# A change to a kernel

A Trainium2 kernel in Tile. Each change is traced through the code before it is run; then its result is given, and at the end why.

## The inputs

From the reference program:

~~~python
D_MODEL = 1024
BATCH = 1
SEQ = 256
DEPTH = 2
N_MIXERS = 2
N_HEADS = 8
HEAD_DIM = D_MODEL // N_HEADS
DIFF_HALF = HEAD_DIM // 2
MOBA_BLOCK = 256
MOBA_TOPK = 3
Q_BLOCK = 128
D_FF = -(-8 * D_MODEL // (3 * 256)) * 256
N_BUCKETS = 32
MAX_EXACT = N_BUCKETS // 2
MAX_DISTANCE = 2048
N_MOBA_LAYERS = (DEPTH + 1) // 2
N_DIFF_LAYERS = DEPTH // 2
RMS_EPS = 1e-6
NEG_INF = -1e30
DEPTH_2 = 1
N_MIXERS_2 = 3
CONF_CONV_WIDTH = 31
POOL_WINDOWS = (2, 4, 8, 16)
POOL_GROUPS = len(POOL_WINDOWS)
POOL_GROUP_DIM = D_MODEL // POOL_GROUPS
SHORT_CONV_WIDTH = 3
FFN_CONV_WIDTH = 3
D_FF_2 = 2816
LN_EPS = 1e-5
N_A = (DEPTH_2 + N_MIXERS_2 - 1) // N_MIXERS_2
N_B = (DEPTH_2 + N_MIXERS_2 - 2) // N_MIXERS_2
N_C = (DEPTH_2 + N_MIXERS_2 - 3) // N_MIXERS_2
_drawn_inputs = setup_inputs
def setup_inputs(seed=0):
    out = dict(first_inputs(seed))
    for name, value in second_inputs(seed + 1).items():
        if name != "x":
            out[name + "_2"] = value
    return out
def setup_inputs(seed=0):
    import zlib
    import numpy as np
    out = dict(_drawn_inputs(seed))
    spreads = {}
    factors = {'mod_b_2': 2.814,
     'norm_pre_mix_2': 5.671,
     'norm_post_mix_2': 6.04,
     'norm_pre_ffn_2': 4.676,
     'norm_post_ffn_2': 6.213,
     'a_pw1_b_2': 8.0,
     'a_dw_b_2': 7.641,
     'a_ln_g_2': 5.156,
     'a_ln_b_2': 8.0,
     'a_pw2_b_2': 8.0,
     'f_dw_b_2': 8.0}
    for name, (base, spread) in spreads.items():
        noise = np.random.default_rng([zlib.crc32(name.encode()), seed]).standard_normal(out[name].shape)
        drawn = base * np.exp(spread * noise) if base else spread * noise
        out[name] = __import__('jax').numpy.asarray(drawn.astype(out[name].dtype))
    for name, factor in factors.items():
        out[name] = (out[name] * factor).astype(out[name].dtype)
    return out
~~~

## The kernel

This version passes the check below.

~~~python
import math
from contextlib import ExitStack
import numpy as np
import concourse.bass as bass
import concourse.tile as tile
from concourse import mybir
from concourse.masks import make_identity
from concourse._compat import with_exitstack
F32 = mybir.dt.float32
F32R = mybir.dt.float32r
AF = mybir.ActivationFunctionType
ALU = mybir.AluOpType
PSUM = bass.MemoryType.PSUM
DRAM = bass.MemoryType.DRAM
P = 128
S = 256
D = 1024
NH = 8
DH = 128
FF = 2816
NK = D // P
EPS = 1e-6
LN_EPS = 1e-5
CW = 31
N_BUCKETS = 32
MAX_DISTANCE = 2048
BIG = 1e30
DVE_TILES = 2
PE_TILES = tuple(range(DVE_TILES, D // P))
UW = S + CW
def bucket_rows():
    exact = N_BUCKETS // 2
    rel = np.maximum(255 - np.arange(384), 0)
    nf = np.maximum(rel, 1).astype(np.float32)
    large = exact + (np.log(nf / np.float32(exact)) / np.float32(math.log(MAX_DISTANCE / exact))
                     * np.float32(N_BUCKETS - exact)).astype(np.int32)
    large = np.minimum(large, N_BUCKETS - 1)
    b = np.where(rel < exact, rel, large)
    return (b[None, :] == np.arange(N_BUCKETS)[:, None]).astype(np.float32)
@with_exitstack
def net(ctx: ExitStack, tc: tile.TileContext, a, out):
    nc = tc.nc
    def pool(name, bufs, **kw):
        return ctx.enter_context(tc.tile_pool(name=name, bufs=bufs, **kw))
    one = pool("one", 1)
    rawp = pool("rawp", 4)
    hlp = pool("hlp", 8)
    coef = pool("coef", 3)
    two = pool("two", 2)
    work = pool("work", 10)
    small = pool("small", 4)
    big = pool("big", 1)
    acc = pool("acc", 4, space=PSUM)
    up = pool("up", 2, space=PSUM)
    tr = pool("tr", 2, space=PSUM)
    dram = pool("dram", 1, space=DRAM)
    spare = ["v", "oh", "ol"]
    def load(parts):
        if spare:
            raw = big.tile([P, 2048], F32, name="raw0", tag=spare.pop())
        else:
            raw = rawp.tile([P, 2048], F32, name="raw")
        for dst, src in parts(raw):
            nc.sync.dma_start(dst, src)
        return raw
    def parked(*tags):
        rooms = []
        for tag in tags:
            if tag == "q":
                for _ in range(2):
                    t = two.tile([P, 1024], F32R, name="park", tag=tag)
                    rooms.append(t)
            else:
                t = big.tile([P, 2, 1024], F32R, name="park", tag=tag)
                rooms += [t[:, 0, :], t[:, 1, :]]
        return rooms
    def split(raw, blocks=False, rooms=None):
        pieces = []
        for j in range(2):
            r = raw[:, 1024 * j:1024 * j + 1024]
            if rooms:
                h, l = rooms[2 * j], rooms[2 * j + 1]
            else:
                h = hlp.tile([P, 1024], F32R, name="h")
                l = hlp.tile([P, 1024], F32R, name="l")
            if blocks:
                r = raw.rearrange("p (k n) -> p k n", k=8)[:, :, j * P:j * P + P]
                h, l = (t.rearrange("p (k n) -> p k n", k=8) for t in (h, l))
            nc.scalar.activation(h, r, AF.Copy)
            for k in (slice(0, 4), slice(4, 8)) if blocks else (slice(0, 512), slice(512, 1024)):
                nc.vector.tensor_sub(l[:, k], r[:, k], h[:, k].bitcast(F32))
            pieces.append((h, l))
        return pieces
    def rows_unit(w, k0, c0, rooms=None):
        return split(load(lambda raw: [(
            raw.rearrange("p (k n) -> p k n", k=2),
            w[k0 * P:k0 * P + 256, c0:c0 + 1024].rearrange("(k p) n -> p k n", p=P))]), rooms=rooms)
    def cols_unit(w, cols):
        width = 256 // len(cols)
        def parts(raw):
            v = raw.rearrange("p (k n) -> p k n", k=8)
            return [(v[:, :, i * width:i * width + width],
                     w[:, c:c + width].rearrange("(k p) n -> p k n", p=P))
                    for i, c in enumerate(cols)]
        return split(load(parts), blocks=True)
    def half_unit(w, q, cols, rooms=None):
        def parts(raw):
            v = raw.rearrange("p (k n) -> p k n", k=4)
            return [(v[:, :, i * 256:i * 256 + 256],
                     w[512 * q:512 * q + 512, c:c + 256].rearrange("(k p) n -> p k n", p=P))
                    for i, c in enumerate(cols)]
        return [tuple(t.rearrange("p (k n) -> p k n", k=2) for t in hl) for hl in split(load(parts), rooms=rooms)]
    def mm3(ps, lh, ll, rh, rl, start, stop):
        nc.tensor.matmul(ps, lh, rh, start=start, stop=False, skip_group_check=True)
        nc.tensor.matmul(ps, lh, rl, start=False, stop=False, skip_group_check=True)
        nc.tensor.matmul(ps, ll, rh, start=False, stop=stop, skip_group_check=True)
    ident = one.tile([P, P], F32, name="ident")
    make_identity(nc, ident)
    ones32 = one.tile([P, 32], F32, name="ones32")
    nc.vector.memset(ones32, 1.0)
    mhalf = one.tile([P, 1], F32, name="mhalf")
    nc.gpsimd.memset(mhalf, -0.5)
    x = one.tile([P, 2, D], F32, name="x")
    def silu_vec(src, name):
        c = one.tile([P, 8], F32, name=name + "_v")
        nc.sync.dma_start(c, src.rearrange("(p k) -> p k", p=P))
        cs = one.tile([P, 8], F32, name=name + "_s")
        nc.scalar.activation(cs, c, AF.Silu)
        return cs
    c1 = silu_vec(a["c"][0], "c1")
    c2 = silu_vec(a["c_2"][0], "c2")
    def halves(t):
        return [t[:, 0:512], t[:, 512:1024]]
    def bcast(vec):
        return bass.AP(tensor=vec.tensor, offset=vec.offset, ap=[[0, P], [1, D]])
    def bcast_coef(vec):
        t = coef.tile([P, D], F32, name="coef")
        nc.sync.dma_start(t, bcast(vec))
        return t
    scratch = dram.tile([18, D], F32, name="scratch")
    bquad = one.tile([P, 256], F32, name="bquad")
    gquad = one.tile([P, 256], F32, name="gquad")
    for t in (bquad, gquad):
        nc.gpsimd.memset(t, 0.0)
    def load_quad(vec, t):
        nc.sync.dma_start(t.rearrange("(g r) n -> g r n", r=32)[:, 0, :], vec.rearrange("(g n) -> g n", g=4))
        return t
    def mod_load(w, j, r):
        return load(lambda raw: [(
            raw.rearrange("p (k n) -> p k n", k=2),
            w[:, j * D:j * D + D].rearrange("(p k) n -> p k n", k=8)[:, 2 * r:2 * r + 2, :])])
    def mod_sum(w, j, c, init=None):
        t = None
        for r in range(4):
            raw = mod_load(w, j, r)
            for kk in range(2):
                k = 2 * r + kk
                src = raw[:, 1024 * kk:1024 * kk + 1024]
                if k == 0:
                    t = one.tile([P, D], F32, name="gemv")
                if k == 0 and init is None:
                    nc.vector.tensor_scalar(t, src, c[:, 0:1], None, op0=ALU.mult)
                else:
                    nc.vector.scalar_tensor_tensor(t, src, c[:, k:k + 1], t if k else init, op0=ALU.mult, op1=ALU.add)
            yield t if r == 3 else None
    def mod_finish(ps, b, j, g, slot):
        bq = load_quad(b[j * D:j * D + D], bquad)
        row = work.tile([P, 256], F32, name="row", tag="w")
        nc.vector.tensor_add(row, ps, bq)
        if g is not None:
            gq = load_quad(g, gquad)
            if j % 3 == 1:
                nc.vector.scalar_tensor_tensor(row, row, 1.0, gq, op0=ALU.add, op1=ALU.mult)
            else:
                nc.vector.tensor_mul(row, row, gq)
        nc.sync.dma_start(scratch[slot].rearrange("(g n) -> g n", g=4),
                          row.rearrange("(g r) n -> g r n", r=32)[:, 0, :])
    jobs = []
    for layer in range(3):
        if layer < 2:
            w, b, c = a["ada_w"][layer], a["ada_b"][layer], c1
            gains = [a["norm_g"][layer, i] for i in range(4)]
        else:
            w, b, c = a["mod_w_2"][0], a["mod_b_2"][0], c2
            gains = [a[n][0] for n in ("norm_pre_mix_2", "norm_post_mix_2", "norm_pre_ffn_2", "norm_post_ffn_2")]
        g_of = {0: None, 1: gains[0], 2: gains[1], 3: None, 4: gains[2], 5: gains[3]}
        for j in (1, 0, 2, 4, 3, 5):
            jobs.append((w, b, j, g_of[j], layer * 6 + j, c))
    done = set()
    def background():
        for w, b, j, g, slot, c in jobs[2:]:
            for t in mod_sum(w, j, c):
                if t is not None:
                    ps = tr.tile([P, 512], F32, name="tr")
                    for q in range(4):
                        nc.tensor.matmul(ps[32 * q:32 * q + 32, 0:256], ones32, t[:, 256 * q:256 * q + 256],
                                         start=True, stop=True, tile_position=(0, 32 * q), skip_group_check=True)
                    mod_finish(ps[:, 0:256], b, j, g, slot)
                    done.add(slot)
                yield
    bg = background()
    plan = {"left": 0, "slots": 0}
    def bg_plan(steps, slots):
        plan.update(left=steps, slots=slots)
    def bg_step():
        if plan["slots"] <= 0:
            return
        n = -(-plan["left"] // plan["slots"])
        plan["slots"] -= 1
        plan["left"] -= n
        for _ in range(n):
            next(bg, None)
    def fetch(layer, j):
        slot = layer * 6 + j
        while slot not in done:
            next(bg)
        return bcast_coef(scratch[slot])
    def first_coefs():
        ones = one.tile([1, P], F32, name="ones")
        nc.vector.memset(ones, 1.0)
        banks = [[acc.tile([P, 512], F32, name="acc") for _ in range(2)] for _ in range(2)]
        gains = [up.tile([P, 512], F32, name="up") for _ in range(2)]
        rows = [two.tile([1, D], F32, name="brow", tag="q") for _ in range(2)]
        grow = two.tile([1, D], F32, name="grow", tag="kk")
        def spread(ps, row, stop):
            for n in range(2):
                nc.tensor.matmul(ps[n], ones, row[:, 512 * n:512 * n + 512], start=True, stop=stop)
        def products(i):
            w, b, j, g, slot, c = jobs[i]
            for r in range(4):
                raw = mod_load(w, j, r)
                if i == r == 0:
                    for m in range(2):
                        nc.sync.dma_start(rows[m], b[None, jobs[m][2] * D:jobs[m][2] * D + D])
                    nc.sync.dma_start(grow, g[None, :])
                if r == 0:
                    spread(banks[i], rows[i], False)
                if i == 0 and r == 3:
                    for h in range(2):
                        nc.sync.dma_start(x[:, h, :], a["x"][0, h * P:h * P + P, :])
                for kk in range(2):
                    k = 2 * r + kk
                    for n in range(2):
                        c0 = 1024 * kk + 512 * n
                        nc.tensor.matmul(banks[i][n], c[:, k:k + 1].to_broadcast([P, P]), raw[:, c0:c0 + 512],
                                         start=False, stop=k == 7)
        products(0)
        spread(gains, grow, True)
        gain = coef.tile([P, D], F32, name="coef")
        A = coef.tile([P, D], F32, name="coef")
        for n in range(2):
            sl = slice(512 * n, 512 * n + 512)
            nc.scalar.activation(gain[:, sl], gains[n], AF.Copy)
            nc.vector.scalar_tensor_tensor(A[:, sl], banks[0][n], 1.0, gain[:, sl], op0=ALU.add, op1=ALU.mult)
        products(1)
        return halves(A), banks[1]
    nb = big.tile([P, NH, S], F32, name="nb")
    def bias_tiles():
        tab = two.tile([N_BUCKETS, NH], F32, name="tab", tag="kk")
        nc.sync.dma_start(tab, a["rel_bias"])
        hot = two.tile([N_BUCKETS, 384], F32, name="hot", tag="kk")
        nc.sync.dma_start(hot, a["hot"])
        ps = tr.tile([P, 512], F32, name="tr")
        nc.tensor.matmul(ps[:NH, 0:384], tab, hot, start=True, stop=True)
        u = two.tile([NH, 384], F32, name="urow", tag="kk")
        nc.vector.tensor_scalar(u, ps[:NH, 0:384], -1.0, None, op0=ALU.mult)
        nc.vector.memset(u[:, 256:384], BIG)
        d = dram.tile([NH, 384], F32, name="biasrows")
        nc.sync.dma_start(d, u)
        flip = work.tile([P, P], F32, name="flip", tag="w")
        nc.sync.dma_start(flip, a["flip"])
        for i in range(NH // 2):
            t = two.tile([P, 2, S], F32, name="toep", tag="kk")
            nc.sync.dma_start(t, bass.AP(tensor=d.tensor, offset=d.offset + 768 * i, ap=[[1, P], [384, 2], [1, S]]))
            ps = tr.tile([P, 512], F32, name="tr")
            nc.tensor.matmul(ps, flip, t.rearrange("p h n -> p (h n)"), start=True, stop=True)
            nc.scalar.activation(nb[:, 2 * i:2 * i + 2, :].rearrange("p h n -> p (h n)"), ps, AF.Copy)
    lam_init = 0.8 - 0.6 * math.exp(-0.3 * 1)
    nlam = one.tile([P, 1], F32, name="nlam")
    def lam_col():
        v = a["diff_lambda"][0]
        t = two.tile([P, 4, 64], F32, name="lamv", tag="kk")
        nc.sync.dma_start(t, bass.AP(tensor=v.tensor, offset=v.offset, ap=[[0, P], [64, 4], [1, 64]]))
        e = small.tile([P, 2], F32, name="lame")
        j = two.tile([P, 64], F32, name="lamj", tag="kk")
        for i in range(2):
            nc.vector.scalar_tensor_tensor(j, t[:, 2 * i, :], 1.0, t[:, 2 * i + 1, :], op0=ALU.mult, op1=ALU.mult,
                                           accum_out=e[:, i:i + 1])
        ex = small.tile([P, 2], F32, name="lamx")
        nc.scalar.activation(ex, e, AF.Exp)
        df = small.tile([P, 1], F32, name="lamd")
        nc.vector.tensor_sub(df, ex[:, 1:2], ex[:, 0:1])
        nc.vector.tensor_scalar(nlam, df, -lam_init, None, op0=ALU.add)
    vcol = one.tile([P, 41], F32, name="vcol")
    fcol = one.tile([P, 4, 44], F32, name="fcol")
    dcol = one.tile([P, DVE_TILES, CW], F32, name="dcol")
    def columns():
        r1 = two.tile([41, P], F32, name="rowsa", tag="kk")
        at = 0
        for v, n in ((a["a_pw1_b_2"][0], 16), (a["a_dw_b_2"][0], 8), (a["a_ln_g_2"][0], 8),
                     (a["a_ln_b_2"][0], 8), (a["diff_subln_g"][0], 1)):
            nc.sync.dma_start(r1[at:at + n, :], v.rearrange("(k p) -> k p", p=P))
            at += n
        ps = tr.tile([P, 512], F32, name="tr")
        nc.tensor.transpose(ps[:, :41], r1, ident[:41, :41])
        nc.vector.tensor_copy(vcol, ps[:, :41])
        nc.vector.tensor_scalar(vcol[:, 40:41], vcol[:, 40:41], 1.0 - lam_init, None, op0=ALU.mult)
        for i in range(4):
            rf = two.tile([44, P], F32, name="rowsf", tag="kk")
            v = a["f_dw_b_2"][0] if i == 3 else a["f_dw_w_2"][0, i]
            nc.sync.dma_start(rf, v.rearrange("(k p) -> k p", p=P))
            ps = tr.tile([P, 512], F32, name="tr")
            nc.tensor.transpose(ps[:, :44], rf, ident[:44, :44])
            nc.vector.tensor_copy(fcol[:, i, :], ps[:, :44])
        rd = two.tile([CW, DVE_TILES * P], F32, name="rowsd", tag="kk")
        nc.sync.dma_start(rd, a["a_dw_w_2"][0, :, 0:DVE_TILES * P])
        ps = tr.tile([P, 512], F32, name="tr")
        for t in range(DVE_TILES):
            nc.tensor.transpose(ps[:, t * CW:t * CW + CW], rd[:, t * P:t * P + P], ident[:CW, :CW])
        nc.vector.tensor_copy(dcol.rearrange("p t k -> p (t k)"), ps[:, :DVE_TILES * CW])
    sel = one.tile([P, 32], F32, name="sel")
    taps = one.tile([P, 8, 32], F32, name="taps")
    conv_lhs = {}
    def conv_taps():
        w = a["a_dw_w_2"][0]
        for j in range(4):
            rows = slice(32 * j, 32 * j + 32)
            nc.vector.tensor_copy(sel[rows, :], ident[rows, rows])
        for i in range(2):
            r = work.tile([P, 4, 32], F32, name="tapr", tag="w")
            if i == 1:
                nc.vector.memset(r[96:128, 3, :], 0.0)
            for q in range(4):
                m = 4 * i + q
                n = min(4, CW - 4 * m)
                nc.sync.dma_start(r[32 * q:32 * q + 32, 0:n, :],
                                  bass.AP(tensor=w.tensor, offset=w.offset + 4 * m * D, ap=[[32, 32], [D, n], [1, 32]]))
            ps = tr.tile([P, 512], F32, name="tr")
            nc.tensor.transpose(ps[:, 0:P], r.rearrange("p j c -> p (j c)"), ident)
            nc.vector.tensor_copy(taps[:, 4 * i:4 * i + 4, :].rearrange("p m t -> p (m t)"), ps[:, 0:P])
    def conv_weights(ts):
        for t in ts:
            i = PE_TILES.index(t)
            if i < 4:
                if i % 2 == 0:
                    base = big.tile([P, 2, 8, 4, 32], F32, name="dwl", tag=("oh", "ol")[i // 2])
                d = base[:, i % 2]
            elif i == 4:
                d = one.tile([P, 8, 4, 32], F32, name="dwl4", tag="gemv")
            else:
                d = coef.tile([P, 8, 4, 32], F32, name="dwl5", tag="coef")
            for m in range(8):
                nc.vector.tensor_tensor(d[:, m], taps[:, m, 4 * t:4 * t + 4].unsqueeze(2).to_broadcast([P, 4, 32]),
                                        sel[:, None, :].to_broadcast([P, 4, 32]), op=ALU.mult)
            conv_lhs[t] = d
    b_pw1, b_dw, ln_g, ln_b, subg = (vcol[:, i:j] for i, j in ((0, 16), (16, 24), (24, 32), (32, 40), (40, 41)))
    def squares(ss, i, src):
        junk = one.tile([P, 512], mybir.dt.bfloat16, name="junk")
        nc.scalar.activation(junk, src, AF.Square, scale=1.0 / 32, accum_out=ss[:, i:i + 1])
    def rstd_of(ss):
        v = small.tile([P, 1], F32, name="var")
        nc.gpsimd.tensor_scalar(v, ss[:, 0:1], ss[:, 1:2], EPS, op0=ALU.add, op1=ALU.add)
        r = small.tile([P, 1], F32, name="rstd")
        nc.gpsimd.tensor_tensor(r, v, mhalf, op=ALU.pow)
        return r
    def scaled(src, by):
        ss = small.tile([P, 2], F32, name="ss")
        ts = []
        for n in range(2):
            squares(ss, n, src[n])
            t = two.tile([P, 512], F32, name="hn")
            nc.vector.tensor_mul(t, src[n], by[n])
            ts.append(t)
        return ts, rstd_of(ss)
    def residual(h, ys, gate):
        ts, r = scaled(ys, halves(gate))
        for n in range(2):
            sl = slice(512 * n, 512 * n + 512)
            nc.vector.scalar_tensor_tensor(x[:, h, sl], ts[n], r, x[:, h, sl], op0=ALU.mult, op1=ALU.add)
    def new_T(name):
        th = big.tile([P, NK, S], F32R, name=name + "h")
        tl = big.tile([P, NK, S], F32R, name=name + "l")
        return th, tl
    def norm_T(h, scale, shift, T):
        ts, r = scaled(halves(x[:, h, :]), scale)
        for n, t in enumerate(ts):
            nc.vector.scalar_tensor_tensor(t, t, r, shift[n], op0=ALU.mult, op1=ALU.add)
        for n, t in enumerate(ts):
            ps = tr.tile([P, 512], F32, name="tr")
            for q in range(4):
                nc.tensor.transpose(ps[:, q * P:q * P + P], t[:, q * P:q * P + P], ident)
            v = ps.rearrange("p (k n) -> p k n", k=4)
            dst = [u[:, 4 * n:4 * n + 4, h * P:h * P + P] for u in T]
            nc.scalar.activation(dst[0], v, AF.Copy)
            nc.vector.tensor_sub(dst[1], v, dst[0].bitcast(F32))
    def tok(T, k, h):
        return [t[:, k, h * P:h * P + P] for t in T]
    def rows_matmul(ps, T, unit, k0, h, nk, ns=(0, 1)):
        last = k0 + 2 == nk
        order = [(i, n) for n in ns for i in range(2)] if last else [(i, n) for i in range(2) for n in ns]
        for i, n in order:
            lh, ll = tok(T, k0 + i, h)
            wh, wl = unit[i]
            sl = slice(512 * n, 512 * n + 512)
            mm3(ps[n], lh, ll, wh[:, sl], wl[:, sl], k0 + i == 0, k0 + i == nk - 1)
    def project(T, w, c0, tags=(), between=None, early=0):
        ps = [[acc.tile([P, 512], F32, name="acc") for _ in range(2)] for _ in range(2)]
        units = []
        for u in range(4):
            units.append(rows_unit(w, 2 * u, c0, parked(*tags) if u == 0 else None))
            bg_step()
            if u == 3:
                for e in range(early):
                    rows_matmul(ps[1], T, units[e], 2 * e, 1, NK)
                    between(3 + e)
            rows_matmul(ps[0], T, units[u], 2 * u, 0, NK)
            if between and u < 3:
                between(u)
        yield 0, ps[0]
        for n in range(2):
            for u in range(early, 4):
                rows_matmul(ps[1], T, units[u], 2 * u, 1, NK, (n,))
        yield 1, ps[1]
    def cols_matmul(ps, T, unit, between=None):
        for b, (wh, wl) in enumerate(unit):
            for k in range(NK):
                mm3(ps[:, b, :], wh[:, k, :], wl[:, k, :], T[0][:, k, :], T[1][:, k, :], k == 0, k == NK - 1)
            if between:
                between()
    def lead(T, w, cols, count):
        units, tiles = [], []
        def half(j, h):
            ps = up.tile([P, 512], F32, name="up")
            for i, (wh, wl) in enumerate(units[j]):
                for kk in range(2):
                    k = 2 * i + kk
                    lh, ll = tok(T, k, h)
                    mm3(ps, lh, ll, wh[:, kk, :], wl[:, kk, :], k == 0, k == NK - 1)
            nc.scalar.activation(tiles[j][:, h, :], ps, AF.Copy)
        for j in range(count):
            units.append([pc for q in range(2) for pc in half_unit(
                w, q, [c + 256 * j for c in cols], parked("v", "nb") if j == q == 0 else None)])
            t = two.tile([P, 2, 512], F32, name="led", tag="q")
            tiles.append(t)
            half(j, 0)
        for j in range(count):
            half(j, 1)
            for b in range(2):
                ps = tr.tile([P, 512], F32, name="tr")
                for i in range(2):
                    for h in range(2):
                        c0 = 256 * i + 128 * b
                        nc.tensor.transpose(ps[:, 256 * i + 128 * h:256 * i + 128 * h + 128],
                                            tiles[j][:, h, c0:c0 + 128], ident)
                yield ps.rearrange("p (b n) -> p b n", b=2)
    def col_blocks(T, w, cols, n, count=2):
        yield from lead(T, w, cols, count)
        for t in range(2 * count, n):
            ps = up.tile([P, 512], F32, name="up")
            pv = ps.rearrange("p (b n) -> p b n", b=2)
            cols_matmul(pv, T, cols_unit(w, [c + t * P for c in cols]))
            yield pv
    def block(diff, h, blk, q, kk, v, T):
        nk = P * (blk + 1)
        qs = slice(blk * P, blk * P + P)
        vs = slice(h * DH, h * DH + DH)
        nc2 = 2 if diff else 1
        ps = up.tile([P, 512], F32, name="up")
        mn = small.tile([P, 2], F32, name="mn")
        sm = small.tile([P, 2], F32, name="sm")
        e = []
        for c in range(nc2):
            sc = slice(c * nk, c * nk + nk)
            nc.tensor.matmul(ps[:, sc], q[:, c, qs] if diff else q[:, qs], kk[:, 0:nk], start=True, stop=True)
        for c in range(nc2):
            sc = slice(c * nk, c * nk + nk)
            s = work.tile([P, nk], F32, name="sc", tag="w")
            nc.vector.tensor_tensor_reduce(out=s, in0=ps[:, sc], in1=nb[:, h, S - nk:], scale=1.0, scalar=3.0e38,
                                           op0=ALU.add, op1=ALU.min, accum_out=mn[:, c:c + 1])
            nc.scalar.activation(s, s, AF.Exp, bias=mn[:, c:c + 1], scale=-1.0, accum_out=sm[:, c:c + 1])
            e.append(s)
        r = small.tile([P, 2], F32, name="rs")
        nc.vector.reciprocal(r[:, 0:nc2], sm[:, 0:nc2])
        if diff:
            rl = small.tile([P, 1], F32, name="rl")
            nc.vector.tensor_mul(rl, r[:, 1:2], nlam)
            nc.vector.tensor_scalar(e[1], e[1], rl, None, op0=ALU.mult)
            nc.vector.scalar_tensor_tensor(e[0], e[0], r[:, 0:1], e[1], op0=ALU.mult, op1=ALU.add)
        else:
            nc.vector.tensor_scalar(e[0], e[0], r[:, 0:1], None, op0=ALU.mult)
        yield
        pt = tr.tile([P, 512], F32, name="tr")
        for i in range(blk + 1):
            nc.tensor.transpose(pt[:, i * P:i * P + P], e[0][:, i * P:i * P + P], ident)
        et = work.tile([P, nk], F32, name="et", tag="w")
        nc.scalar.activation(et, pt[:, 0:nk], AF.Copy)
        po = up.tile([P, 512], F32, name="up")
        for i in range(blk + 1):
            lr = (v[:, i, vs], et[:, i * P:i * P + P])
            nc.tensor.matmul(po[:, 0:P], *(lr[::-1] if diff else lr), start=i == 0, stop=i == blk)
        if not diff:
            nc.scalar.activation(T[0][:, h, qs], po[:, 0:P], AF.Copy)
            nc.vector.tensor_sub(T[1][:, h, qs], po[:, 0:P], T[0][:, h, qs].bitcast(F32))
            return
        ss = small.tile([P, 1], F32, name="oss")
        junk = one.tile([P, 512], mybir.dt.bfloat16, name="junk")
        nc.scalar.activation(junk[:, 0:128], po[:, 0:P], AF.Square, accum_out=ss)
        var = small.tile([P, 1], F32, name="ovar")
        nc.gpsimd.tensor_scalar(var, ss, 1.0 / DH, EPS, op0=ALU.mult, op1=ALU.add)
        r = small.tile([P, 1], F32, name="orstd")
        nc.gpsimd.tensor_tensor(r, var, mhalf, op=ALU.pow)
        o = work.tile([P, P], F32, name="on", tag="w")
        nc.vector.tensor_scalar(o, po[:, 0:P], r, None, op0=ALU.mult)
        yield
        pn = tr.tile([P, 512], F32, name="tr")
        nc.tensor.transpose(pn[:, 0:P], o, ident)
        nc.scalar.activation(T[0][:, h, qs], pn[:, 0:P], AF.Identity, scale=subg)
        nc.vector.scalar_tensor_tensor(T[1][:, h, qs], pn[:, 0:P], subg, T[0][:, h, qs].bitcast(F32),
                                       op0=ALU.mult, op1=ALU.subtract)
    def attention(diff, T, w_qkv, w_o, first):
        v = big.tile([P, 2, D], F32, name="v")
        for h, ps in project(T, w_qkv, 2 * D, ("oh", "ol")):
            for n in range(2):
                nc.scalar.activation(v[:, h, 512 * n:512 * n + 512], ps[n], AF.Copy)
        O = new_T("o")
        pairs = []
        flight, waiting = [], []
        def advance(new=None):
            if new is not None:
                flight.append(new)
            for g in flight[::-1] if new is None else [new] + flight[-2::-1]:
                if next(g, flight) is flight:
                    flight.remove(g)
        def heads(i):
            q, kk = pairs[i]
            for blk in range(2):
                for hh in range(2):
                    waiting.append(lambda hh=hh, blk=blk: block(diff, 2 * i + hh, blk, q[:, hh], kk[:, hh], v, O))
        def step():
            if waiting:
                advance(waiting.pop(0)())
            elif flight:
                advance()
        for i in range(4):
            pq = acc.tile([P, 512], F32, name="acc")
            cols_matmul(pq.rearrange("p (b n) -> p b n", b=2), T, cols_unit(w_qkv, [256 * i]), step)
            bg_step()
            pv = pq.rearrange("p (b n) -> p b n", b=2)
            if diff:
                q = two.tile([P, 2, 2, S], F32, name="q")
                nc.gpsimd.memset(q[64:128, :, 0, :], 0.0)
                nc.gpsimd.memset(q[0:64, :, 1, :], 0.0)
                for cc in range(2):
                    rows = slice(64 * cc, 64 * cc + 64)
                    nc.scalar.activation(q[rows, :, cc, :], pv[rows], AF.Copy, scale=-64.0 ** -0.5)
            else:
                q = two.tile([P, 2, S], F32, name="q")
                nc.scalar.activation(q, pv, AF.Copy, scale=-float(DH) ** -0.5)
            pk = acc.tile([P, 512], F32, name="acc")
            cols_matmul(pk.rearrange("p (b n) -> p b n", b=2), T, cols_unit(w_qkv, [D + 256 * i]), step)
            bg_step()
            kk = two.tile([P, 2, S], F32, name="kk")
            nc.scalar.activation(kk, pk.rearrange("p (b n) -> p b n", b=2), AF.Copy)
            pairs.append((q, kk))
            heads(i)
        step()
        def between(u):
            step()
            while u == 3 and (waiting or flight):
                step()
        yield from project(O, w_o, 0, (), between, 1)
    def swiglu(T, w_in, w_out, hooks):
        NCH = FF // 256
        LAG = 2
        ups, hid, downs = {}, {}, {}
        banks = [[acc.tile([P, 512], F32, name="acc") for _ in range(2)] for _ in range(2)]
        def up_load(j):
            ups[j] = [pc for q in range(2) for pc in half_unit(w_in, q, [256 * j, FF + 256 * j],
                                                               parked("v", "q") if j == q == 0 else None)]
        def up_half(j, h):
            ps = up.tile([P, 512], F32, name="up")
            for i, (wh, wl) in enumerate(ups[j]):
                for kk in range(2):
                    k = 2 * i + kk
                    lh, ll = tok(T, k, h)
                    mm3(ps, lh, ll, wh[:, kk, :], wl[:, kk, :], k == 0, k == NK - 1)
            g = work.tile([P, 256], F32, name="sg", tag="w")
            nc.scalar.activation(g, ps[:, 0:256], AF.Silu)
            m = work.tile([P, 256], F32, name="m", tag="w")
            nc.vector.tensor_mul(m, g, ps[:, 256:512])
            hid[j, h] = m
        def turn(j, h):
            m = hid.pop((j, h))
            ps = tr.tile([P, 512], F32, name="tr")
            for i in range(2):
                nc.tensor.transpose(ps[:, i * P:i * P + P], m[:, i * P:i * P + P], ident)
            mh = work.tile([P, 2, P], F32R, name="mh", tag="w")
            ml = work.tile([P, 2, P], F32R, name="ml", tag="w")
            v = ps[:, 0:256].rearrange("p (b n) -> p b n", b=2)
            nc.scalar.activation(mh, v, AF.Copy)
            nc.vector.tensor_sub(ml, v, mh.bitcast(F32))
            hid[j, h] = (mh, ml)
        def down_half(j, h, ns=(0, 1)):
            mh, ml = hid[j, h]
            for n in ns:
                sl = slice(512 * n, 512 * n + 512)
                for b, (wh, wl) in enumerate(downs[j]):
                    mm3(banks[h][n], mh[:, b, :], ml[:, b, :], wh[:, sl], wl[:, sl],
                        j == 0 and b == 0, j == NCH - 1 and b == 1)
        for j in range(LAG):
            up_load(j)
            up_half(j, 0)
        for j in range(LAG):
            up_half(j, 1)
            turn(j, 0)
            turn(j, 1)
        late = []
        for j in range(LAG, NCH + LAG):
            if j < NCH:
                up_load(j)
                up_half(j, 0)
                up_half(j, 1)
                bg_step()
                if j in hooks:
                    hooks[j]()
            d = j - LAG
            downs[d] = rows_unit(w_out, 2 * d, 0)
            down_half(d, 0)
            if d < NCH - 3:
                down_half(d, 1)
            else:
                late.append(d)
            if j < NCH:
                turn(j, 0)
                turn(j, 1)
            bg_step()
        yield 0, banks[0]
        for n in range(2):
            for d in late:
                down_half(d, 1, (n,))
        yield 1, banks[1]
    def conformer(T, w1, w2, b2):
        lw = conv_lhs
        ud = dram.tile([D, UW], F32, name="ud")
        us = {}
        z = None
        for t, pv in enumerate(col_blocks(T, w1, [0, D], NK)):
            if t == 0:
                z = big.tile([P, NK, S], F32, name="z", tag="nb")
            if t == 4:
                conv_weights(PE_TILES[4:])
            sg = work.tile([P, S], F32, name="sg", tag="w")
            nc.scalar.activation(sg, pv[:, 1, :], AF.Sigmoid, bias=b_pw1[:, 8 + t:9 + t])
            if t in PE_TILES:
                u = two.tile([P, UW], F32, name="up", tag="kk")
            else:
                if not us:
                    ub = big.tile([P, DVE_TILES, UW], F32, name="ud", tag="v")
                u = us[t] = ub[:, t, :]
            nc.gpsimd.memset(u[:, 0:CW - 1], 0.0)
            nc.gpsimd.memset(u[:, S + CW - 1:], 0.0)
            nc.vector.scalar_tensor_tensor(u[:, CW - 1:S + CW - 1], pv[:, 0, :], b_pw1[:, t:t + 1], sg,
                                           op0=ALU.add, op1=ALU.mult)
            if t in PE_TILES:
                nc.sync.dma_start(ud[t * P:t * P + P, :], u)
        def conv_dve(ts):
            for t in ts:
                nc.scalar.activation(z[:, t, :], us[t][:, 0:S], AF.Identity, scale=dcol[:, t, 0:1],
                                     bias=b_dw[:, t:t + 1])
            for i in range(1, CW):
                for t in ts:
                    nc.vector.scalar_tensor_tensor(z[:, t, :], us[t][:, i:i + S], dcol[:, t, i:i + 1], z[:, t, :],
                                                   op0=ALU.mult, op1=ALU.add)
        ends = {}
        def conv_pe(t, h):
            ur = hlp.tile([P, 4, P + 28], F32, name="ur", tag="hl"[t % 2])
            for j in range(4):
                src = ud[t * P:t * P + P, h * P + j:]
                nc.sync.dma_start(ur[32 * j:32 * j + 32], bass.AP(tensor=ud.tensor, offset=src.offset,
                                                                ap=[[UW, 32], [32 * UW, 4], [1, P + 28]]))
            ps = acc.tile([P, 512], F32, name="acc")
            for m in range(8):
                for g in range(4):
                    mm = nc.tensor.matmul(ps[32 * g:32 * g + 32, 0:P], lw[t][:, m, g, :], ur[:, g, 4 * m:4 * m + P],
                                          start=m == 0, stop=m == 7, tile_position=(0, 32 * g), skip_group_check=True)
            ends[t, h] = mm.ins
            nc.scalar.activation(z[:, t, h * P:h * P + P], ps[:, 0:P], AF.Identity, bias=b_dw[:, t:t + 1])
        G = new_T("t")
        def ln_stats(h):
            hs = slice(h * P, h * P + P)
            pss = []
            st = small.tile([P, 2, 6], F32, name="bst")
            for n in range(2):
                ps = tr.tile([P, 512], F32, name="tr")
                for q in range(4):
                    with tc.issue_after(ends[max(PE_TILES[0], min(PE_TILES[-1], 4 * n + q + 2)), h]):
                        nc.tensor.transpose(ps[:, q * P:q * P + P], z[:, 4 * n + q, hs], ident)
                nc.vector.bn_stats(st[:, n, :], ps)
                pss.append(ps)
            mv = small.tile([P, 2], F32, name="bmv")
            nc.vector.bn_aggr(mv, st)
            var = small.tile([P, 1], F32, name="var")
            nc.gpsimd.tensor_scalar(var, mv[:, 1:2], LN_EPS, None, op0=ALU.add)
            r = small.tile([P, 1], F32, name="rstd")
            nc.gpsimd.tensor_tensor(r, var, mhalf, op=ALU.pow)
            ts = []
            for n in range(2):
                t = two.tile([P, 512], F32, name="hn")
                nc.vector.tensor_scalar(t, pss[n], mv[:, 0:1], r, op0=ALU.subtract, op1=ALU.mult)
                ts.append(t)
            return ts
        def ln_apply(h, ts):
            hs = slice(h * P, h * P + P)
            for n, t in enumerate(ts):
                ps = up.tile([P, 512], F32, name="up")
                sv = two.tile([P, 4, P], F32, name="sv", tag="kk")
                for q in range(4):
                    nc.tensor.transpose(ps[:, q * P:q * P + P], t[:, q * P:q * P + P], ident)
                for q in range(4):
                    k = 4 * n + q
                    nc.scalar.activation(sv[:, q, :], ps[:, q * P:q * P + P], AF.Silu, scale=ln_g[:, k:k + 1],
                                         bias=ln_b[:, k:k + 1])
                dst = [g[:, 4 * n:4 * n + 4, hs] for g in G]
                nc.scalar.activation(dst[0], sv, AF.Copy)
                nc.vector.tensor_sub(dst[1], sv, dst[0].bitcast(F32))
        conv_dve(range(DVE_TILES))
        for t in PE_TILES:
            conv_pe(t, 0)
        ts = ln_stats(0)
        for t in PE_TILES[:3]:
            conv_pe(t, 1)
        ln_apply(0, ts)
        for t in PE_TILES[3:]:
            conv_pe(t, 1)
        ts = ln_stats(1)
        def between(u):
            if u == 1:
                ln_apply(1, ts)
        bb = two.tile([P, D], F32, name="bb", tag="q")
        nc.sync.dma_start(bb, bcast(b2))
        for h, ps in project(G, w2, 0, (), between):
            ys = []
            for n in range(2):
                y = two.tile([P, 512], F32, name="y", tag="kk")
                nc.vector.tensor_add(y, ps[n], bb[:, 512 * n:512 * n + 512])
                ys.append(y)
            yield h, ys
    def conv_ffn(T, w_up, w_down):
        NT = FF // P
        banks = [[acc.tile([P, 512], F32, name="acc") for _ in range(2)] for _ in range(2)]
        hid, downs = {}, {}
        blocks = col_blocks(T, w_up, [0, FF], NT)
        def up_tile(t):
            pv = next(blocks)
            zz = two.tile([P, 2, S], F32, name="zz", tag="q")
            for b in range(2):
                f = b * 22 + t
                nc.scalar.activation(zz[:, b, :], pv[:, b, :], AF.Identity, scale=fcol[:, 2, f:f + 1],
                                     bias=fcol[:, 3, f:f + 1])
                for i in range(2):
                    lag = 2 - i
                    nc.vector.scalar_tensor_tensor(zz[:, b, lag:], pv[:, b, 0:S - lag], fcol[:, i, f:f + 1],
                                                   zz[:, b, lag:], op0=ALU.mult, op1=ALU.add)
            g = work.tile([P, 256], F32, name="sg", tag="w")
            nc.scalar.activation(g, zz[:, 0, :], AF.Silu)
            m = work.tile([P, 256], F32, name="m", tag="w")
            nc.vector.tensor_mul(m, g, zz[:, 1, :])
            mh = work.tile([P, S], F32R, name="mh", tag="w")
            ml = work.tile([P, S], F32R, name="ml", tag="w")
            nc.scalar.activation(mh, m, AF.Copy)
            nc.vector.tensor_sub(ml, m, mh.bitcast(F32))
            hid[t] = (mh, ml)
        def down_half(t, h, ns=(0, 1)):
            mh, ml = (m[:, h * P:h * P + P] for m in hid[t])
            wh, wl = downs[t // 2][t % 2]
            for n in ns:
                sl = slice(512 * n, 512 * n + 512)
                mm3(banks[h][n], mh, ml, wh[:, sl], wl[:, sl], t == 0, t == NT - 1)
        late = []
        LAG = 2
        for t in range(NT + LAG):
            if t < NT:
                up_tile(t)
                bg_step()
            d = t - LAG
            if d >= 0:
                if d % 2 == 0:
                    downs[d // 2] = rows_unit(w_down, d, 0)
                down_half(d, 0)
                if d < NT - 4:
                    down_half(d, 1)
                else:
                    late.append(d)
        yield 0, banks[0]
        for n in range(2):
            for d in late:
                down_half(d, 1, (n,))
        yield 1, banks[1]
    first = first_coefs()
    T = new_T("t")
    for h in range(2):
        norm_T(h, first[0], first[1], T)
    bias_tiles()
    lam_col()
    hooks = ({4: columns, 6: conv_taps}, {5: lambda: conv_weights(PE_TILES[0:2]), 7: lambda: conv_weights(PE_TILES[2:4])})
    stages = []
    for layer in range(2):
        w_qkv, w_o = ((a["moba_w_qkv"][0], a["moba_w_o"][0]), (a["diff_w_qkv"][0], a["diff_w_o"][0]))[layer]
        stages.append((layer, 2, lambda T, l=layer, q=w_qkv, o=w_o: attention(l == 1, T, q, o, l == 0)))
        stages.append((layer, 5, lambda T, l=layer: swiglu(T, a["ffn_w_in"][l], a["ffn_w_out"][l], hooks[l])))
    stages.append((2, 2, lambda T: conformer(T, a["a_pw1_w_2"][0], a["a_pw2_w_2"][0], a["a_pw2_b_2"][0])))
    stages.append((2, 5, lambda T: conv_ffn(T, a["f_up_w_2"][0], a["f_down_w_2"][0])))
    plans = ((12, 12), (20, 20), (4, 12), (24, 20), (0, 0), (4, 8))
    for i, (layer, gate, run) in enumerate(stages):
        bg_plan(*plans[i])
        for h, ys in run(T):
            if h == 0:
                g = fetch(layer, gate)
                if i + 1 < len(stages):
                    l2, j2 = (layer, 3) if gate == 2 else (layer + 1, 0)
                    scale, shift = halves(fetch(l2, j2 + 1)), halves(fetch(l2, j2))
                    T = new_T("o" if i == 4 else "t")
            residual(h, ys, g)
            if i + 1 < len(stages):
                norm_T(h, scale, shift, T)
            else:
                for n in range(2):
                    sl = slice(512 * n, 512 * n + 512)
                    nc.sync.dma_start(out[0, h * P:h * P + P, sl], x[:, h, sl])
_INS = ["x", "c", "rel_bias", "ada_w", "ada_b", "norm_g", "moba_w_qkv", "moba_w_o", "diff_w_qkv", "diff_w_o",
        "diff_lambda", "diff_subln_g", "ffn_w_in", "ffn_w_out", "c_2", "mod_w_2", "mod_b_2", "norm_pre_mix_2",
        "norm_post_mix_2", "norm_pre_ffn_2", "norm_post_ffn_2", "a_pw1_w_2", "a_pw1_b_2", "a_dw_w_2", "a_dw_b_2",
        "a_ln_g_2", "a_ln_b_2", "a_pw2_w_2", "a_pw2_b_2", "f_up_w_2", "f_dw_w_2", "f_dw_b_2", "f_down_w_2"]
def kernel(**inputs):
    import concourse.bacc as _bacc
    from concourse.bass_utils import run_bass_kernel_spmd as _run
    nc = _bacc.Bacc("TRN2", target_bir_lowering=False, num_devices=1)
    arrays, aps = {}, {}
    host = {n: np.ascontiguousarray(inputs[n]) for n in _INS}
    host["hot"] = bucket_rows()
    host["flip"] = np.ascontiguousarray(np.eye(P, dtype=np.float32)[::-1])
    for n, v in host.items():
        arrays[f"in_{n}_dram"] = v
        aps[n] = nc.dram_tensor(f"in_{n}_dram", v.shape, mybir.dt.from_np(v.dtype), kind="ExternalInput").ap()
    out = nc.dram_tensor("out_0_dram", (1, S, D), F32, kind="ExternalOutput").ap()
    with tile.TileContext(nc) as tc:
        net(tc, aps, out)
    r = _run(nc, [arrays], core_ids=[0])
    return r.results[0]["out_0_dram"]
~~~

## The check

Each version is built for the chip and then run in the instruction-level simulator with its race detector on. The run must end, and the outputs must be finite and agree with the reference within bounds. A version can fail by a data race, a semaphore race, a deadlock, NaN or inf, wrong values, a read of memory that it has not written, or a refusal by the build. The simulator fills memory that was never written with NaN and refuses most reads of bytes that still belong to an earlier tile. Tile gives a tile its slot at its first write; tiles of one tag take their slots in the order in which the code first writes them, while other ready work may be reordered; a deadlock over slots is found when the kernel is built. The race detector takes semaphore waits and drains, with what follows from them, as order. Queue order serves between TensorE's matmuls and transposes, except in the row-tile case below; on another engine it does not order a compute instruction's write after an earlier compute instruction's read, whatever the distance. It also counts as data races, when nothing orders them, two engines on one PSUM bank and 32-partition quadrant, reads included; two matmuls from different row tiles of one tiling mode into one bank and quadrant; and two Pool instructions in which different Q7 cores both read or both write the same 16 partitions, the cores being counted from each operand's start partition. A wait on an engine's compute instruction covers its earlier compute instructions. Most reads of SBUF or PSUM bytes last written under another tensor's name are refused, padding included.

## Change 1, to the kernel above

~~~diff
--- before.py
+++ after.py
@@ -121,14 +121,14 @@
     mhalf = one.tile([P, 1], F32, name="mhalf")
     nc.gpsimd.memset(mhalf, -0.5)
     x = one.tile([P, 2, D], F32, name="x")
-    def silu_vec(src, name):
+    def silu_vec(src, name, queue):
         c = one.tile([P, 8], F32, name=name + "_v")
-        nc.sync.dma_start(c, src.rearrange("(p k) -> p k", p=P))
+        queue.dma_start(c, src.rearrange("(p k) -> p k", p=P))
         cs = one.tile([P, 8], F32, name=name + "_s")
         nc.scalar.activation(cs, c, AF.Silu)
         return cs
-    c1 = silu_vec(a["c"][0], "c1")
-    c2 = silu_vec(a["c_2"][0], "c2")
+    c1 = silu_vec(a["c"][0], "c1", nc.sync)
+    c2 = silu_vec(a["c_2"][0], "c2", nc.gpsimd)
     def halves(t):
         return [t[:, 0:512], t[:, 512:1024]]
     def bcast(vec):
@@ -215,45 +215,58 @@
         while slot not in done:
             next(bg)
         return bcast_coef(scratch[slot])
-    def first_coefs():
-        ones = one.tile([1, P], F32, name="ones")
+    def first_coefs(T):
+        ones = two.tile([P, P], F32, name="ones", tag="kk")
         nc.vector.memset(ones, 1.0)
-        banks = [[acc.tile([P, 512], F32, name="acc") for _ in range(2)] for _ in range(2)]
-        gains = [up.tile([P, 512], F32, name="up") for _ in range(2)]
         rows = [two.tile([1, D], F32, name="brow", tag="q") for _ in range(2)]
         grow = two.tile([1, D], F32, name="grow", tag="kk")
-        def spread(ps, row, stop):
+        nc.gpsimd.dma_start(grow, jobs[0][3][None, :])
+        for m in range(2):
+            nc.gpsimd.dma_start(rows[m], jobs[m][1][None, jobs[m][2] * D:jobs[m][2] * D + D])
+        def spread(row, k, start=True, stop=True, ps=None):
+            ps = ps or [acc.tile([P, 512], F32, name="acc") for _ in range(2)]
             for n in range(2):
-                nc.tensor.matmul(ps[n], ones, row[:, 512 * n:512 * n + 512], start=True, stop=stop)
-        def products(i):
+                nc.tensor.matmul(ps[n], ones[0:k, :], row[:, 512 * n:512 * n + 512], start=start, stop=stop)
+            return ps
+        def sums(i):
             w, b, j, g, slot, c = jobs[i]
+            t = (one, coef)[i].tile([P, D], F32, name="first", tag=("gemv", "coef")[i])
             for r in range(4):
-                raw = mod_load(w, j, r)
-                if i == r == 0:
-                    for m in range(2):
-                        nc.sync.dma_start(rows[m], b[None, jobs[m][2] * D:jobs[m][2] * D + D])
-                    nc.sync.dma_start(grow, g[None, :])
-                if r == 0:
-                    spread(banks[i], rows[i], False)
-                if i == 0 and r == 3:
+                raw = load(lambda raw: [(
+                    raw[:, 1024 * kk:1024 * kk + 1024],
+                    w[:, j * D:j * D + D].rearrange("(p k) n -> p k n", k=8)[:, 2 * r + kk, :]) for kk in range(2)])
+                if i == 0 and r == 2:
                     for h in range(2):
                         nc.sync.dma_start(x[:, h, :], a["x"][0, h * P:h * P + P, :])
                 for kk in range(2):
                     k = 2 * r + kk
-                    for n in range(2):
-                        c0 = 1024 * kk + 512 * n
-                        nc.tensor.matmul(banks[i][n], c[:, k:k + 1].to_broadcast([P, P]), raw[:, c0:c0 + 512],
-                                         start=False, stop=k == 7)
-        products(0)
-        spread(gains, grow, True)
+                    for n in range(2) if r == 3 else range(1):
+                        sl = slice(512 * n, 512 * n + 512) if r == 3 else slice(0, 1024)
+                        src = raw[:, 1024 * kk:1024 * kk + 1024][:, sl]
+                        if k == 0:
+                            nc.vector.tensor_scalar(t, src, c[:, 0:1], None, op0=ALU.mult)
+                        else:
+                            nc.vector.scalar_tensor_tensor(t[:, sl], src, c[:, k:k + 1], t[:, sl], op0=ALU.mult, op1=ALU.add)
+                yield t
+        gps = spread(grow, 1)
         gain = coef.tile([P, D], F32, name="coef")
+        for n in range(2):
+            nc.scalar.activation(gain[:, 512 * n:512 * n + 512], gps[n], AF.Copy)
+        aps = spread(rows[0], 1, True, False)
+        t = list(sums(0))[-1]
+        spread(t, P, False, True, aps)
         A = coef.tile([P, D], F32, name="coef")
-        for n in range(2):
-            sl = slice(512 * n, 512 * n + 512)
-            nc.scalar.activation(gain[:, sl], gains[n], AF.Copy)
-            nc.vector.scalar_tensor_tensor(A[:, sl], banks[0][n], 1.0, gain[:, sl], op0=ALU.add, op1=ALU.mult)
-        products(1)
-        return halves(A), banks[1]
+        for r, t in enumerate(sums(1)):
+            if r == 0:
+                for n in range(2):
+                    sl = slice(512 * n, 512 * n + 512)
+                    nc.vector.scalar_tensor_tensor(A[:, sl], aps[n], 1.0, gain[:, sl], op0=ALU.add, op1=ALU.mult)
+                sps = spread(rows[1], 1, True, False)
+            if r == 1:
+                part = scaled(halves(x[:, 0, :]), halves(A))
+        spread(t, P, False, True, sps)
+        for h in range(2):
+            norm_T(h, halves(A), sps, T, None if h else part)
     nb = big.tile([P, NH, S], F32, name="nb")
     def bias_tiles():
         tab = two.tile([N_BUCKETS, NH], F32, name="tab", tag="kk")
@@ -381,8 +394,8 @@
         th = big.tile([P, NK, S], F32R, name=name + "h")
         tl = big.tile([P, NK, S], F32R, name=name + "l")
         return th, tl
-    def norm_T(h, scale, shift, T):
-        ts, r = scaled(halves(x[:, h, :]), scale)
+    def norm_T(h, scale, shift, T, part=None):
+        ts, r = part or scaled(halves(x[:, h, :]), scale)
         for n, t in enumerate(ts):
             nc.vector.scalar_tensor_tensor(t, t, r, shift[n], op0=ALU.mult, op1=ALU.add)
         for n, t in enumerate(ts):
@@ -796,10 +809,8 @@
             for d in late:
                 down_half(d, 1, (n,))
         yield 1, banks[1]
-    first = first_coefs()
     T = new_T("t")
-    for h in range(2):
-        norm_T(h, first[0], first[1], T)
+    first_coefs(T)
     bias_tiles()
     lam_col()
     hooks = ({4: columns, 6: conv_taps}, {5: lambda: conv_weights(PE_TILES[0:2]), 7: lambda: conv_weights(PE_TILES[2:4])})
~~~

### Trace

1. Hunks in order.
 - `silu_vec` takes a `queue`; `c1` loads through `nc.sync`, `c2` through `nc.gpsimd`. Tiles are still [128, 8].
 - `first_coefs(T)`: `ones` moves from pool `one` [1, 128] to `two`, tag "kk", [128, 128]. `grow` (kk) and `rows` (q) load on the gpsimd queue. `spread` allocates its own pair of `acc` banks, or extends a given pair. `products` becomes the generator `sums`, a VectorE sum in tag "gemv" (i=0) or "coef" (i=1). The function now also runs `scaled` and `norm_T`.
 - `norm_T` gains `part`.
 - At the end, `T = new_T("t")` precedes `first_coefs(T)`, and the old loop goes.

2. The small loads on the gpsimd queue. `c2` is F32 [128, 8] from a F32 vector, so it has no cast or transpose. `grow` is [1, 1024] from `jobs[0][3][None, :]`, which is `norm_g[0, 0]`. `rows[m]` is [1, 1024] from `b[j*D : j*D+D]`, with j=1 for m=0 and j=0 for m=1, since the job order is `(1, 0, 2, 4, 3, 5)`. The Trainium skill puts plain DMAs on this path and has them run on the same 16 DMA engines. Do readers wait for completion? The reads are a Silu activation and matmuls on tiles that Tile tracks, so each gets a semaphore wait. No order is taken from the queue itself.

3. Slots of tag "kk" (2). First writes in code order: `ones` by `nc.vector.memset(ones, 1.0)`, then `grow`. Next come `tab` and `hot` in `bias_tiles`. `tab` needs one release: `grow` ends with `gps = spread(grow, 1)`. `hot` needs the release of `ones`, since `tab` is held until the matmul that also reads `hot`. `ones` is last read in `spread(t, P, False, True, sps)`, traced before `bias_tiles`. Nothing before that matmul needs a third kk slot. The tag size stays 4096 bytes, since `grow` already required it and `ones` is 512. No cycle here.

4. Slots of "q", "coef" and "gemv". "q" holds two `rows`, and the next user comes in attention, after both were read. "coef" has 3 slots. First writes are `gain` (ScalarE copies), then `first` of `sums(1)` at k=0, then `A`, which is written only after the first yield. That is three tiles for three slots, although `A`'s `tile()` call precedes `sums(1)`. The first `bcast_coef` comes much later. "gemv" has one slot: `sums(0)`'s tile is last read by `spread(t, P, False, True, aps)`, and `mod_sum` takes the slot after it. Both sizes are the existing [128, 1024].

5. PSUM slots of "acc" (4). `gps` takes 2 and `aps` takes 2. `sps` is a third pair and must wait for one to go. Could that wait close on itself? `gps` is read by the two ScalarE copies into `gain`, which depend only on `ones`, `grow` and a free coef slot. These are issued before `spread(rows[1], 1, True, False)`. `aps` also frees at the two `A` instructions. Neither depends on `sps`. Attention's `project` needs four later; `sps` frees at `norm_T(1)`'s second vector read, which precedes it. The `up` banks are no longer used here. No cycle.

6. Accumulation flags. For `aps[n]`: K=1 matmul of `ones[0:1, :]` with `rows[0]`, start True, stop False; later K=128 with `ones[0:128, :]` and `t`, start False, stop True. Each of the two 512-column F32 outputs fills exactly one bank. Does another group's start clear these bits? The Trainium skill says a `first_mm` clears the whole bank over the written quadrants and that bank only. `gps`, `aps` and `sps` are in different live banks, and no third matmul writes `aps[n]` between. K=1 and K=128 operands both start at partition 0, so neither goes to a different row tile start; TensorE queue order serves. The `ps = ps or [...]` test takes a non-empty list as given. The result is bias plus sum, in all 128 partitions.

7. `sums(0)` by hand. r=0: `raw` gets two DMAs, columns 0–1023 from k=0 and 1024–2047 from k=1. The lambda is called inside `load`, so r and j are current. k=0: `t = src * c[:, 0:1]`, full width. k=1: range(1), sl = 0:1024, `t = src*c[:,1]+t`. r=2: k=4, 5, and the `x` loads are issued. r=3: k=6 and 7, each in halves 0:512 and 512:1024. Every column receives all eight products. With `(p k)` layouts for both c and w, partition p holds rows 8p to 8p+7, so the ones matmul finishes the 1024-row contraction. In-place output equals in1 exactly, in SBUF. All operands start at partition 0, so no two inputs lie in different quadrants.

8. Raw buffers. Eight loads as before: `spare.pop()` gives "ol", "oh", "v", then five use `rawp` with 4 slots. Load 7 waits for load 3, whose reader is `sums(0)` at r=3, independent of load 7. The parked "oh"/"ol" rooms in attention wait for raw reads that precede them. Does any read meet unwritten bytes? Both 1024-column halves are written in full under the name `raw0` or `raw` before the reads.

9. `sums(1)` and the norm. The generator yields at r=0, 1, 2, 3. At r=0, `A[:, sl] = (aps + 1) * gain`: one PSUM input, one SBUF input, legal on VectorE. At r=1, `part = scaled(halves(x[:, 0, :]), halves(A))`; x was loaded inside `sums(0)`, and A was just written. After the loop, `t` is the tile with k=0..7 all added; then `sps` is closed. `norm_T(0, ..., part)` unpacks `(ts, r)`; `part` is a tuple, so `part or scaled(...)` keeps it. `shift[n]` is `sps[n]` [128, 512], one PSUM input with `t` in SBUF.

10. "hn" has 2 slots. `part`'s two tiles live until `norm_T(0)` transposes them; `norm_T(1)` then asks for two more. Nothing between writes an `hn`, so no wait closes a loop. `small` tiles `ss`, `var` and `rstd` have 4 slots each, and only `part`'s `rstd` is held, until the scaling in `norm_T(0)`. `scaled` and `norm_T` are defined before the call at the end.

11. Neighbours and removed blocks. On Pool, the DMAs stand beside memsets and the `rstd_of` pair; the pair's operands keep partitions 0–127 from partition 0. The removed `products` matmuls took their semaphore waits with them, as Tile generates every wait. `mod_load` survives for `mod_sum`. `background` still starts at `jobs[2:]`, and no `fetch` asks for slot 0 or 1. Memory shrinks by the old `ones`.

12. Forecast. No step found a fault. The riskiest new access is the `sps` pair reusing `acc` banks; it is closed by `nc.scalar.activation(gain[:, 512 * n:512 * n + 512], gps[n], AF.Copy)`, which drains `gps` without needing `sps`. Next is the split accumulation in `aps`, closed by start=False on the second matmul in an undisturbed bank. Residual risk lies in the scheduler's reordering around tags, where no cycle was found. The version is expected to pass.

Verdict before the run: it passes the check (chance of passing: 90 in 100).

### Result

The version passed the check.

## Why change 1 passed

A near version read memory that it had not written, or went out of bounds:

~~~text
RuntimeError: Attempt to read data for sbuf tensor grow_126 (id: 28) accessed memory that's uninitialized
~~~

From that version to this one:

~~~diff
--- before.py
+++ after.py
@@ -122,12 +122,12 @@
     nc.gpsimd.memset(mhalf, -0.5)
     x = one.tile([P, 2, D], F32, name="x")
-    def silu_vec(src, name):
+    def silu_vec(src, name, queue):
         c = one.tile([P, 8], F32, name=name + "_v")
-        nc.sync.dma_start(c, src.rearrange("(p k) -> p k", p=P))
+        queue.dma_start(c, src.rearrange("(p k) -> p k", p=P))
         cs = one.tile([P, 8], F32, name=name + "_s")
         nc.scalar.activation(cs, c, AF.Silu)
         return cs
-    c1 = silu_vec(a["c"][0], "c1")
-    c2 = silu_vec(a["c_2"][0], "c2")
+    c1 = silu_vec(a["c"][0], "c1", nc.sync)
+    c2 = silu_vec(a["c_2"][0], "c2", nc.gpsimd)
     def halves(t):
         return [t[:, 0:512], t[:, 512:1024]]
@@ -221,4 +221,7 @@
         rows = [two.tile([1, D], F32, name="brow", tag="q") for _ in range(2)]
         grow = two.tile([1, D], F32, name="grow", tag="kk")
+        nc.gpsimd.dma_start(grow, jobs[0][3][None, :])
+        for m in range(2):
+            nc.gpsimd.dma_start(rows[m], jobs[m][1][None, jobs[m][2] * D:jobs[m][2] * D + D])
         def spread(row, k, start=True, stop=True, ps=None):
             ps = ps or [acc.tile([P, 512], F32, name="acc") for _ in range(2)]
@@ -233,8 +236,4 @@
                     raw[:, 1024 * kk:1024 * kk + 1024],
                     w[:, j * D:j * D + D].rearrange("(p k) n -> p k n", k=8)[:, 2 * r + kk, :]) for kk in range(2)])
-                if i == r == 0:
-                    for m in range(2):
-                        nc.sync.dma_start(rows[m], b[None, jobs[m][2] * D:jobs[m][2] * D + D])
-                    nc.sync.dma_start(grow, g[None, :])
                 if i == 0 and r == 2:
                     for h in range(2):
~~~

The place most easily broken is the order in which `grow` is written and read. `gps = spread(grow, 1)` and `aps = spread(rows[0], 1, True, False)` now stand before `list(sums(0))` starts the generator. In the near version the only DMAs into `grow` and `rows` sat inside that generator, under `if i == r == 0:`, so the matmul in `spread` was traced ahead of any write. That run ended with "sbuf tensor grow_126 ... uninitialized"; the reader is likely that first matmul, since the message does not name it.

The passing version issues `nc.gpsimd.dma_start(grow, jobs[0][3][None, :])` and the two `rows[m]` DMAs right after the tiles are made, ahead of every `spread`. Tile tracks a dependency on a write already traced, so each matmul now waits for its DMA. The rule comes from the message and the check: memory never written may not be read by a matmul such as this one. The code shows the order.

`rows[0]` had the same fault in the near version, but the run stopped on `grow` (not run). `rows[1]` was read only after `sums(0)` had loaded it. The move of `c2` to another queue has no part in this. The reused `acc` banks also hold: `gps` is drained into `gain` before `sps` is needed.

On a chip. No chip run of this version is shown, and a pass in the simulator leaves that open.

The trace in hindsight. The forecast was right. The result is in line with steps 3 to 6: `kk`, `coef` and `acc` find their slots, and the split groups in `aps` and `sps` add up right. The weak place is step 2. It says of the reads that "each gets a semaphore wait", but never sets the DMA into `grow` against `gps = spread(grow, 1)` in code order, which is what the near version got wrong. Step 12 names the `sps` pair as riskiest; the near run points to `grow` instead. Step 8 counts loads from 0: 0 to 2 use the spare tags, 3 to 6 the four `rawp` slots, and 7 waits for 3, as stated.

To carry over. When a read is moved ahead of a generator or loop, check that the DMA filling its tile is not still inside that generator: in straight code Tile by itself does not order a read after a write traced later.
